# A change to a kernel

A Trainium2 kernel in raw Bass. Each change is traced through the code before it is run; then its result is given, and at the end why.

## The inputs

From the reference program:

~~~python
D_MODEL = 1024
BATCH = 1
SEQ = 256
DEPTH = 2
HEAD_DIM = 64
ROPE_THETA = 500000.0
ROPE_FRAC = 4
EPS = 1e-6
Q_BLOCK = 128
A_WIDTH = D_MODEL // 2
A_GROUPS = 4
A_GDIM = A_WIDTH // A_GROUPS
A_CHUNK = 128
B_HEADS = 8
B_QK_DIM = 32
B_V_DIM = 2 * B_QK_DIM
B_WIDTH = B_HEADS * B_V_DIM
C_WIDTH = D_MODEL // 2
C_KERNEL = 31
D_HEADS = 8
D_KV_GROUPS = 2
D_WIDTH = D_HEADS * HEAD_DIM
CMP_BLOCK = 32
CMP_STRIDE = 16
CMP_HIDDEN = 2 * HEAD_DIM
SLC_BLOCK = 64
SLC_TOPK = 16
WINDOW = 512
MEM_TOKENS = 256
M_HEADS = 4
M_WIDTH = M_HEADS * HEAD_DIM
MIX_WIDTH = A_WIDTH + B_WIDTH + M_WIDTH
EVEN_SPLITS = (A_WIDTH, A_WIDTH, A_WIDTH,
               2 * B_HEADS * B_QK_DIM, 2 * B_HEADS * B_QK_DIM, B_WIDTH, B_WIDTH,
               M_WIDTH, M_WIDTH)
ODD_SPLITS = (C_WIDTH, C_WIDTH, C_WIDTH,
              D_WIDTH, 6 * D_KV_GROUPS * HEAD_DIM, 3 * D_HEADS, D_WIDTH,
              M_WIDTH, M_WIDTH)
EVEN_IN = sum(EVEN_SPLITS)
ODD_IN = sum(ODD_SPLITS)
DEPTH_2 = 1
def setup_inputs(seed=0):
    out = dict(first_inputs(seed))
    for name, value in second_inputs(seed + 1).items():
        if name != "x":
            out[name + "_2"] = value
    return out
def setup_inputs(seed=0):
    import zlib
    import numpy as np
    out = dict(_drawn_inputs(seed))
    spreads = {}
    factors = {'mem_norm': 8.0,
     'l0_a_vnorm': 5.371,
     'l0_b_qnorm': 3.176,
     'l0_b_knorm': 3.023,
     'l0_b_lk1': 3.407,
     'l0_b_lq2': 200.0,
     'l0_b_subln': 3.843,
     'l0_m_qnorm': 8.0,
     'l0_m_knorm': 8.0,
     'l1_c_conv_b': 4.896,
     'l1_c_norm': 3.642,
     'l1_d_qnorm': 8.0,
     'l1_d_knorm': 8.0,
     'l1_d_cmp_pos_k': 21.539,
     'l1_d_cmp_pos_v': 31.072,
     'l1_m_qnorm': 8.0,
     'l1_m_knorm': 8.0,
     'norm1_w_2': 4.024,
     'merge_gate_b_2': 8.0,
     'ret_gn_w_2': 21.809,
     'lru_conv_b_2': 20.762,
     'lru_b_r_2': 49.715,
     'lru_b_i_2': 41.483,
     'norm2_w_2': 13.13,
     'ffn_conv_b_2': 19.313,
     'norm_f_w_2': 22.813}
    for name, (base, spread) in spreads.items():
        noise = np.random.default_rng([zlib.crc32(name.encode()), seed]).standard_normal(out[name].shape)
        drawn = base * np.exp(spread * noise) if base else spread * noise
        out[name] = __import__('jax').numpy.asarray(drawn.astype(out[name].dtype))
    for name, factor in factors.items():
        out[name] = (out[name] * factor).astype(out[name].dtype)
    return out
~~~

## The kernel

This version passes the check below. Parts that the changes do not touch are left out, as marked.

~~~python
from contextlib import ExitStack
import numpy as np
import concourse.bass as bass
from concourse import mybir
F32 = mybir.dt.float32
F32R = mybir.dt.float32r
I32 = mybir.dt.int32
ALU = mybir.AluOpType
ACT = mybir.ActivationFunctionType
AX_X = mybir.AxisListType.X
P = 128
S = 256
T = S // P
D = 1024
KT = D // P
CH = 512
HC = CH // 2
# ... lines 18 to 22 left out
WHOLE_SLOTS = 2 * SPLIT_SLOTS - 1
LEAD = 2
# ... lines 25 to 32 left out
N_CMP = 15
# ... lines 34 to 47 left out
    for name, width in spec:
# ... lines 49 to 51 left out
L0_FILL = ["a_v", "a_u", "a_g", "b_g"]
L1_FILL = ["c_b", "c_a", "c_g", "d_g"]
# ... lines 54 to 65 left out
class Ring:
    def __init__(self, full, free, names):
        self.full, self.free, self.names = full, free, names
        self.index = {n: i for i, n in enumerate(names)}
        self.after = {}
        assert len(self.index) == len(names)
    def slot(self, name):
        return self.index[name] % len(self.full)
    def claim(self, eng, name):
        turn = self.index[name] // len(self.full)
        if turn > 0:
            eng.wait_ge(self.free[self.slot(name)], turn)
    def arrived(self, eng, name):
        eng.wait_ge(self.full[self.slot(name)], self.index[name] // len(self.full) + 1)
    def read(self, eng, name):
        eng.wait_ge(self.free[self.slot(name)], self.index[name] // len(self.full) + 1)
    def filled(self, ins, name):
        ins.then_inc(self.full[self.slot(name)], 1)
    def freed(self, ins, name, eng):
        ins.then_inc(self.free[self.slot(name)], 1)
        self.read(eng, name)
class Milestones:
    def __init__(self, sem, names):
        self.sem, self.names, self.done = sem, names, 0
    def mark(self, ins, name, eng):
        assert self.names[self.done] == name, (self.names[self.done], name)
        self.done += 1
        ins.then_inc(self.sem, 1)
        eng.wait_ge(self.sem, self.done)
    def wait(self, eng, name):
        eng.wait_ge(self.sem, self.names.index(name) + 1)
class Chain:
    def __init__(self, eng, sem):
        self.eng, self.sem, self.count = eng, sem, 0
# ... lines 100 to 102 left out
        self.eng.wait_ge(self.sem, self.count)
class Unit:
    def __init__(self, kind, head, sub=0):
# ... lines 106 to 112 stand in the diff
            self.keys, self.blocks = (P, S), [(0, 0), (1, 0), (1, 1)]
        else:
            self.keys, self.blocks = (S, S), [(0, 0), (0, 1), (1, 0), (1, 1)]
        self.width = sum(self.keys)
    def seg(self, t):
        return slice(self.keys[0] * t, self.keys[0] * t + self.keys[t])
    def cols(self, t, kb):
# ... lines 120 to 126 stand in the diff
def pieces_at(i, n):
    before = fill_after(i - 1, n) // KT if i else 0
# ... lines 129 to 152 left out
def build(nc, early_d, late_d, positions_d, x_d, mem_d, blocks_d, out_d):
# ... lines 154 to 158 left out
    with ExitStack() as ctx:
        def sb(name, shape, dt=F32):
            return ctx.enter_context(nc.sbuf_tensor(name, shape, dt))
        def sem(name):
            return ctx.enter_context(nc.semaphore(name))
        x = sb("x", [P, T, D])
        h_rows = sb("h_rows", [P, T, D])
        rows = sb("rows", [P, T, 4096])
# ... lines 167 to 178 left out
        mkv = attention[:, 0:2048].rearrange("p (l t n) -> p l t n", l=2, t=T)
        mk_t = attention[:, 2048:3072].rearrange("p (l a s) -> p l a s", l=2, a=2)
        mq_t = attention[:, 3072:3584].rearrange("p (a s) -> p a s", a=2)
# ... lines 182 to 189 left out
        q_t = sb("q_t", [P, 4, S])
        k_t = sb("k_t", [P, 4, S])
        logits = sb("logits", [P, 3, 512])
        gate_tmp = logits[:, 2, :].rearrange("p (t n) -> p t n", t=T)
        probs_t = sb("probs_t", [P, 2, 512])
        scratch = sb("scratch", [P, 1024])
        rope_tmp = sb("rope_tmp", [P, 4, P])
        sumsq = sb("sumsq", [P, 64])
        x_sums = sb("x_sums", [P, 6, T])
        coef = sb("coef", [P, T])
# ... lines 200 to 207 stand in the diff
        gates = sb("gates", [P, T, 24])
        conv_in = [rows[:, f // 2, (f % 2) * (S + 30):(f % 2 + 1) * (S + 30)] for f in range(4)]
# ... lines 210 to 212 left out
        hid = sb("hid", [P, 2, 2 * N_CMP])
        kvc = sb("kvc", [P, 2, 2, 64])
        kc_rows = logits[:, 1, 0:256].rearrange("p (g c d) -> p g c d", g=2, d=64)
# ... lines 216 to 228 stand in the diff
            return rows[:, i // 2, c0 + 512 * (i % 2):c0 + 512 * (i % 2 + 1)]
        ident = E("ident")
        ws_masked = E("a_ws_t")
        loaded = {n: sem(f"{n}_loaded") for n in ("early", "mem", "x", "positions", "late")}
# ... lines 233 to 239 left out
        src_full = Milestones(sem("src_full"), ["cmp", "xc", "lru_y"] + [f"mix{i}" for i in range(4)]
                              + [f"ffn{j}" for j in range(2 * FFN_STEPS)])
        src_lo = Milestones(sem("src_lo"), src_full.names[1:])
        src_hi = Milestones(sem("src_hi"), SRC)
        proj = Ring([sem(f"proj_full{i}") for i in range(2)], [sem(f"proj_free{i}") for i in range(2)], proj_names())
# ... lines 245 to 258 stand in the diff
        NORMS = [("mem", 2), ("x0", 2), ("mk0", 8), ("q", 32), ("k", 32), ("mq0", 8), ("a_v", 8),
                 ("y_b", 16), ("x1", 2), ("dq", 16), ("mk1", 8), ("dk", 8), ("kc", 2), ("mq1", 8), ("y_c", 2), ("x2", 2), ("gn0", 4), ("gn1", 4),
                 ("x3", 2), ("final", 2)]
        mean_ready = Milestones(sem("mean_ready"), [n for n, _ in NORMS])
        rstd_ready = Milestones(sem("rstd_ready"), [n for n, _ in NORMS])
        squares = Milestones(sem("squares"), ["mem", "x0", "x1", "x2", "x3", "final"])
        lam_dots = sem("lam_dots")
        lam_exp = sem("lam_exp")
        gate_m = Milestones(sem("gate_m"), [0, 1])
        fill_act = Milestones(sem("fill_act"), [(0, k, p) for p in range(8) for k in (("square", "tanh") if p < 4 else ("tanh",))] +
                              [(1, "tanh", p) for p in range(4, 8)])
        fill_poly = Milestones(sem("fill_poly"), [(0, p) for p in range(4)])
        ws_ready = sem("ws_ready")
        rest_done = sem("rest_done")
        x_ready = Milestones(sem("x_ready"), ["x1", "x2", "x3", "final"])
        gates_tanh = sem("gates_tanh")
        hid_tanh = Milestones(sem("hid_tanh"), ["k", "v"])
# ... lines 276 to 305 left out
        def slot_left(eng, part):
            if part > 0:
                last = max(j for j in whole_done if j % WHOLE_SLOTS == part - 1)
                eng.wait_ge(*whole_done[last])
# ... lines 310 to 320 left out
        pv_after = {}
# ... lines 322 to 327 left out
        def _(pe):
# ... lines 329 to 337 left out
            def ends(half, sem_, value):
# ... lines 339 to 344 left out
            def fill(ring, mm, name):
                ring.filled(mm, name)
                ring.after[name] = level()
# ... lines 348 to 401 left out
            def out_rest(layer):
# ... lines 403 to 406 left out
                for c in range(4):
                    ring, bank = out_ring(c)
                    use = (f"out{layer}", c)
                    ring.claim(pe, use)
                    for t in range(T):
                        for k in range(2):
                            mm = products(psum[:, bank + ring.slot(use), t * HC:(t + 1) * HC],
# ... lines 414 to 416 left out
                mm.then_inc(rest_done, 1)
                ends(half, rest_done, layer + 1)
            def out_project(layer, early_k, turn_others):
                late_k = [k for k in range(KT) if k not in early_k]
                def add(c, ks):
                    ring, bank = out_ring(c)
                    use = (f"out{layer}", c)
                    w = half_view(use)
                    for t in range(T):
                        for k in ks:
                            mm = products(psum[:, bank + ring.slot(use), t * HC:(t + 1) * HC],
# ... lines 428 to 437 left out
                add(0, late_k)
                add(1, late_k)
# ... lines 440 to 467 stand in the diff
            normed.wait(pe, "mem")
            for j in range(4):
                turn_pair(f"mem{j}", lambda a, t: rows[:, t, (2 * j + a) * P:(2 * j + a + 1) * P])
# ... lines 471 to 488 left out
            normed.wait(pe, "mq0")
# ... lines 490 to 493 left out
            chunk_read(pe, "kv0")
            def operands0(u):
# ... lines 496 to 527 stand in the diff
                xpose.claim(pe, f"z{t}")
                for g in range(4):
                    mm = nc.tensor.matmul(psum[:, XPOSE_BANK + xpose.slot(f"z{t}"), g * P:(g + 1) * P],
# ... lines 531 to 555 left out
            normed.wait(pe, "dq")
# ... lines 557 to 559 left out
            src_full.wait(pe, "cmp")
# ... lines 561 to 582 left out
            for c in range(2):
                mm = nc.tensor.transpose(psum[:, XPOSE_BANK + xpose.slot("hid_t"), c * 2 * N_CMP:(c + 1) * 2 * N_CMP],
# ... lines 585 to 588 left out
            for c in range(2):
                for g in range(2):
                    at = (2 * c + g) * 64
                    mm = nc.tensor.matmul(psum[0:N_CMP, XPOSE_BANK + xpose.slot("kvc"), at:at + 64],
# ... lines 593 to 597 left out
            for g in range(2):
                mm = nc.tensor.transpose(psum[:, XPOSE_BANK + xpose.slot("kc"), g * 16:(g + 1) * 16],
                                         kc_rows[0:16, g].rearrange("p a d -> p (a d)"), ident[0:16, 0:16])
            fill(xpose, mm, "kc")
            normed.wait(pe, "mq1")
# ... lines 603 to 605 left out
            chunk_read(pe, "dkv2")
            def operands1(u):
# ... lines 608 to 621 stand in the diff
                for f in range(4):
                    mm = nc.tensor.transpose(psum[:, XPOSE_BANK + xpose.slot(f"yc{t}"), f * P:(f + 1) * P],
# ... lines 624 to 719 left out
            def ffn_down(i):
                for h in range(2):
# ... lines 722 to 731 left out
                    mm.then_inc(down_done, 1)
# ... lines 733 to 740 left out
        def _(sp):
            sp.dma_start(rows[:, :, 0:D], mem_d.rearrange("(t p) d -> p t d", p=P)).then_inc(loaded["mem"], 16)
# ... lines 743 to 760 left out
        def _(act):
            link = Chain(act, act_chain)
            split = [0]
            def split_to(n):
                while split[0] < min(n, len(HALVES)):
                    j = split[0]
                    if j >= SPLIT_SLOTS:
                        act.wait_ge(*half_done[j - SPLIT_SLOTS])
                    else:
                        slot_left(act, 2 * j)
                    for q in (2 * j, 2 * j + 1):
                        act.wait_ge(quarter_landed[q % RAW_SLOTS], 16 * (q // RAW_SLOTS + 1))
                        nc.scalar.activation(split_part(w_hi, q), raw[:, q % RAW_SLOTS, :],
                                             ACT.Copy).then_inc(w_hi_ready, 1)
                    split[0] += 1
            def arrive(ring, name):
                split_to(ring.after[name] + LEAD)
                ring.arrived(act, name)
            def settle(ring, name):
                split_to(ring.after[name] + LEAD)
                ring.read(act, name)
            def bank_of(use):
                return psum[:, PROJ_BANK + proj.slot(use), :]
            def source_hi(name, dst, gain):
# ... lines 785 to 788 left out
                else:
                    for a in range(2):
                        ins = nc.scalar.activation(dst[:, a, :], bank[:, a * S:(a + 1) * S], ACT.Copy,
                                                   scale=gain[:, a:a + 1])
                src_hi.mark(ins, name, act)
            def source(name, dst, gain):
                arrive(xpose, name)
                bank = psum[:, XPOSE_BANK + xpose.slot(name), :]
                if isinstance(gain, float):
                    ins = nc.scalar.activation(dst, bank.rearrange("p (a s) -> p a s", a=2), ACT.Copy, scale=gain)
                else:
                    for a in range(2):
                        ins = nc.scalar.activation(dst[:, a, :], bank[:, a * S:(a + 1) * S], ACT.Copy,
                                                   scale=gain[:, a:a + 1])
# ... lines 803 to 812 left out
            def square_sums(name, src):
                for t in range(T):
                    ins = nc.scalar.activation(act_tmp[:, :, :].rearrange("p a n -> p (a n)"), src[:, t, 0:D], ACT.Square,
                                               accum_out=x_sums[:, squares.done, t:t + 1])
# ... lines 817 to 819 left out
            def copy_chunk(name, dst, cols=(HC, HC)):
                for half in range(2):
                    arrive(proj, (name, half))
                    c = slice(half * HC, half * HC + cols[half])
                    proj.freed(nc.scalar.activation(
                        dst[:, :, c], bank_of((name, half)).rearrange("p (t n) -> p t n", t=T)[:, :, 0:cols[half]],
                        ACT.Copy), (name, half), act)
            def unit_exp(i, u):
# ... lines 828 to 839 stand in the diff
                    split_to(pv_after[i - 2] + LEAD)
                    act.wait_ge(pv_done, i - 1)
                n = len(u.blocks) * P
                keys = min(P, u.keys[0])
                xpose.freed(nc.scalar.activation(probs_t[0:keys, i % 2, 0:n],
                                                 psum[0:keys, XPOSE_BANK + xpose.slot(("unit", i)), 0:n], ACT.Copy),
                            ("unit", i), act)
            act.wait_ge(loaded["mem"], 16)
            square_sums("mem", rows)
            act.wait_ge(loaded["x"], 16)
            square_sums("x0", x)
            act.wait_ge(loaded["early"], 16)
            even_sources("mem", mem_t[0], E("mem_norm"))
# ... lines 853 to 859 left out
            nc.scalar.activation(lam_tmp[:, 2:4], lam_tmp[:, 0:2], ACT.Exp).then_inc(lam_exp, 1)
# ... lines 861 to 866 left out
            def fill_half(layer, p, name, gelu):
# ... lines 868 to 879 left out
                else:
                    fill_act.mark(nc.scalar.activation(act_tmp[:, p % 2, :], src, ACT.Tanh, scale=0.5),
                                  (layer, "tanh", p), act)
            def fill_tanh(layer, p):
# ... lines 884 to 890 stand in the diff
                        unit_exp(base + i, units[i])
                        for p in pieces_at(i, n):
                            gelu = layer == 0 and p < 4
                            fill_half(layer, p, (fill[p // 2], p % 2), gelu)
                            if gelu:
# ... lines 896 to 911 stand in the diff
            x_ready.wait(act, "x1")
            square_sums("x1", x)
# ... lines 914 to 918 left out
            nc.scalar.activation(gates[:, :, :], rows[:, :, 1280:1304], ACT.Tanh, scale=0.5).then_inc(gates_tanh, 1)
            act.wait_ge(gates_tanh, 1)
            for j, name in enumerate("kv"):
                arrive(xpose, f"hid_{name}")
                hid_tanh.mark(nc.scalar.activation(act_tmp[0:2 * N_CMP, j, 0:P],
                                                   psum[0:2 * N_CMP, XPOSE_BANK + xpose.slot(f"hid_{name}"), 0:P],
# ... lines 925 to 933 stand in the diff
            nc.scalar.activation(act_tmp[:, :, :], rows[:, :, 3584:4096], ACT.Tanh, scale=0.5).then_inc(yc_tanh, 1)
            act.wait_ge(yc_tanh, 1)
# ... lines 936 to 949 left out
            nc.scalar.activation(lam_exp_in[:, :], lam_exp_in[:, :], ACT.Exp).then_inc(lam_neg_exp, 1)
# ... lines 951 to 982 left out
            nc.scalar.activation(rows[:, :, 3072:4096], rows[:, :, 3072:4096], ACT.Sqrt, scale=0.25).then_inc(lru_root, 1)
# ... lines 984 to 993 left out
            for b in range(2):
                for half in range(2):
# ... lines 996 to 1000 left out
                    nc.scalar.activation(act_tmp[:, n % 2, :], bank_of(use), ACT.Tanh, scale=0.5).then_inc(g_tanh, 1)
# ... lines 1002 to 1024 left out
            for i in range(FFN_STEPS):
                for half in range(2):
# ... lines 1027 to 1029 left out
                    nc.scalar.activation(part, part, ACT.Gelu_apprx_tanh).then_inc(conv_gelu, 1)
# ... lines 1031 to 1040 left out
        def _(vec):
# ... lines 1042 to 1044 left out
            def split_to(n):
                split[0] = max(split[0], min(n, len(HALVES)))
            def arrive(ring, name):
                split_to(ring.after[name] + LEAD)
                ring.arrived(vec, name)
            def settle(ring, name):
                split_to(ring.after[name] + LEAD)
                ring.read(vec, name)
# ... lines 1053 to 1086 left out
            def spread(ap, shape, axis):
                return ap.unsqueeze(axis).broadcast_to(shape)
            def scale_from(name, sums, count, factor=1.0):
                n = mean_ready.names.index(name)
                width = NORMS[n][1]
# ... lines 1092 to 1109 left out
            def rope(src, cos, sin, half, tmp=None):
                p, a, g, d = src.shape
                shape = [p, a, g, half]
# ... lines 1113 to 1118 left out
                V.tensor_tensor(tmp[2], x1, s_, ALU.mult)
                link(V.tensor_tensor(tmp[3], x2, c, ALU.mult))
                link(V.tensor_tensor(x1, tmp[0], tmp[1], ALU.subtract))
# ... lines 1122 to 1134 stand in the diff
                r = scale_from(name, x_sums[:, squares.names.index(name), :], D)
                for t in range(T):
# ... lines 1137 to 1162 left out
            V.tensor_tensor(ws[0], ws[1], spread(E("tril_t"), [P, 4, P], 1), ALU.mult).then_inc(ws_ready, 1)
# ... lines 1164 to 1180 left out
            for j, (name, c0, gain, dst) in enumerate((("q", 1536, "b_qnorm", q_t), ("k", 2048, "b_knorm", k_t))):
                chunk_settled("b_" + name)
                v = heads(rows, c0, 16, 32)
# ... lines 1184 to 1228 stand in the diff
                if gelu:
                    fill_act.wait(vec, (layer, "square", p))
                    link(V.tensor_scalar(tmp, tmp, GELU_A, 1.0, ALU.mult, ALU.add))
# ... lines 1232 to 1244 stand in the diff
                    extra(i)
            FILL0_COL = {"a_v": 512, "a_u": 0, "a_g": 1024, "b_g": 3072}
            def piece0(p):
                name, t = L0_FILL[p // 2], p % 2
                fill_piece(0, p, (name, t), rows[:, :, FILL0_COL[name] + HC * t:FILL0_COL[name] + HC * (t + 1)], p < 4)
                if p == 1:
                    chunk_settled("a_v")
                    normed.mark(grouped_norm("a_v", heads(rows, 512, 4, P),
                                             E("a_vnorm").rearrange("p (g d) -> p g d", d=P), 0.5), "a_v", vec)
# ... lines 1254 to 1263 stand in the diff
                arrive(xpose, f"z{t}")
                for g in range(4):
# ... lines 1266 to 1268 left out
                xpose.freed(ins, f"z{t}", vec)
            for t in range(T):
# ... lines 1271 to 1277 stand in the diff
                        "y_b", vec)
            source("yb0_1", y_whole[0][:, 6:8, :], 0.5 * (1.0 - LAM_INIT))
            def residual(layer):
                for c in range(4):
                    ring, bank = out_ring(c)
                    use = (f"out{layer}", c)
                    arrive(ring, use)
                    part = x[:, :, c * HC:(c + 1) * HC]
# ... lines 1286 to 1294 left out
            dq = heads(rows, 0, 8, 64)
# ... lines 1296 to 1299 left out
            bank = psum[:, XPOSE_BANK + xpose.slot("cmp"), :]
            for g in range(2):
                for jh in range(2):
                    at = g * S + 16 * jh
                    ins = V.tensor_tensor(cmp_blocks[:, jh, g], bank[:, at:at + 240].rearrange("p (n j) -> p n j", j=16),
                                          spread(E("cmp_pos")[:, 16 * jh:16 * jh + 16], [P, N_CMP, 16], 1), ALU.add)
# ... lines 1306 to 1312 stand in the diff
            link(rope(dk, E("cos1"), E("sin1"), 8))
            for t in range(T):
                pair = rows[:, t, 3072:3584].rearrange("p (g c d) -> p g c d", c=2, d=64)
# ... lines 1316 to 1323 left out
            first = gates[:, :, 0:24:3]
# ... lines 1325 to 1350 left out
            xpose.freed(V.tensor_copy(kc_t[:, :, :].rearrange("p g n -> p (g n)"),
                                      psum[:, XPOSE_BANK + xpose.slot("kc"), 0:32]), "kc", vec)
# ... lines 1353 to 1359 stand in the diff
                    return
                if name == "c_a":
# ... lines 1362 to 1383 left out
            conv = conv_steps()
            def extra1(i):
# ... lines 1386 to 1394 stand in the diff
            for f in range(4):
                ins = V.tensor_scalar(conv_out[:, f, :], conv_out[:, f, :], 0.5, E("conv_b")[:, f:f + 1],
                                      ALU.mult, ALU.add)
            normed.mark(ins, "conv", vec)
            for t in range(T):
                arrive(xpose, f"yc{t}")
                xpose.freed(V.tensor_copy(rows[:, t, 3584:4096], psum[:, XPOSE_BANK + xpose.slot(f"yc{t}"), :]),
# ... lines 1402 to 1409 stand in the diff
            yc = heads(rows, 3584, 1, 512)
            grouped_norm("y_c", yc, E("c_norm")).then_inc(yc_normed, 1)
# ... lines 1412 to 1611 left out
        def _(pool):
            link = Chain(pool, pool_chain)
            split = [0]
            def split_to(n):
                while split[0] < min(n, len(HALVES)):
                    j = split[0]
                    for q in (2 * j, 2 * j + 1):
                        pool.wait_ge(w_hi_ready, q + 1)
                        if j < SPLIT_SLOTS:
                            slot_left(pool, 2 * j + 1)
                        lo, full, hi = split_part(w_lo, q), raw[:, q % RAW_SLOTS, :], split_part(w_hi, q)
                        for c in range(0, QUARTER, LO_COLS):
                            at = slice(c, c + LO_COLS)
                            ins = nc.gpsimd.tensor_tensor(lo[:, at], full[:, at], hi[:, at].bitcast(F32), ALU.subtract)
                        ins.then_inc(w_lo_ready, 1)
                    split[0] += 1
            link(nc.gpsimd.memset(minus_half[:, :], -0.5))
            def conv_steps():
                products_ = rope_tmp[:, :, :].rearrange("p (b a) s -> p b (a s)", b=2)
                for tap in range(31):
# ... lines 1632 to 1636 left out
                    elif tap == 30:
                        nc.gpsimd.tensor_tensor(dst, dst, part, ALU.add).then_inc(conv_sums, 1)
# ... lines 1639 to 1670 left out
    ends = 16 * np.arange(N_CMP) + 31
# ... lines 1672 to 1766 left out
~~~

## The check

Each version is built for the chip and then run in the instruction-level simulator with its race detector on. The run must end, and the outputs must be finite and agree with the reference within bounds. A version can fail by a data race, a semaphore race, a deadlock, NaN or inf, wrong values, a read of memory that it has not written, or a refusal by the build. The simulator fills memory that was never written with NaN and refuses most reads of bytes that still belong to an earlier tile.

## Change 1, to the kernel above

~~~diff
--- before.py
+++ after.py
@@ -106,7 +106,6 @@
         self.kind, self.head, self.sub = kind, head, sub
         self.causal = kind in ("diff", "slc", "win")
         self.k_rows = 32 if kind == "diff" else 64
-        self.scale = float(self.k_rows) ** -0.5
         if kind == "cmp":
             self.keys, self.blocks = (16, 16), [(0, 0), (1, 0)]
         elif self.causal:
@@ -120,7 +119,8 @@
         at = self.keys[0] * t + P * kb
         return slice(at, at + min(P, self.keys[t]))
 UNITS0 = [Unit("mem", h) for h in range(4)] + [Unit("diff", h, m) for h in range(8) for m in range(2)]
-UNITS1 = [Unit("mem", h) for h in range(4)] + [Unit(k, h) for h in range(8) for k in ("cmp", "slc", "win")]
+UNITS1 = [Unit("mem", h) for h in range(4)] + [Unit(k, h + j) for h in range(0, 8, 2) for k in ("cmp", "slc", "win")
+                                               for j in range(2)]
 FILL_MM = 4 * T * KT
 def fill_after(i, n):
     return min(FILL_MM, FILL_MM * (i + 1) // n)
@@ -200,8 +200,8 @@
         mean_sq = sb("mean_sq", [P, 2, 64])
         rstd = sb("rstd", [P, 2, 64])
         minus_half = sb("minus_half", [P, 64])
-        neg_max = sb("neg_max", [P, 2, T])
-        row_sum = sb("row_sum", [P, 2, T])
+        neg_max = sb("neg_max", [P, 4, T])
+        row_sum = sb("row_sum", [P, 4, T])
         row_inv = sb("row_inv", [P, T])
         row_scale = sb("row_scale", [P, T])
         lam_tmp = sb("lam_tmp", [P, 8])
@@ -216,13 +216,15 @@
         kc_t = sb("kc_t", [P, 2, 16])
         act_tmp = sb("act_tmp", [P, 2, 512])
         psum = ctx.enter_context(nc.psum_tensor("psum", [P, 8, 512], F32))
-        PROJ_BANK, SCORE_BANK, XPOSE_BANK, OUT_BANK = 0, 2, 4, 6
+        PROJ_BANK, SCORE_BANK, XPOSE_BANK, OUT_BANK = 0, 2, 5, 7
         def E(name, rows_=P):
             at, width = e_at[name]
             return early[0:rows_, at:at + width]
         def L(name):
             at, width = l_at[name]
             return late[:, at:at + width]
+        def out_tile(i):
+            return psum[:, OUT_BANK, 128 * (i % 4):128 * (i % 4 + 1)].rearrange("p (t d) -> p t d", t=T)
         def tile_of(c0, f):
             return rows[:, f // 4, c0 + S * (f % 4):c0 + S * (f % 4 + 1)]
         def pair_of(c0, i):
@@ -245,14 +247,11 @@
         xpose = Ring([sem(f"xpose_full{i}") for i in range(2)], [sem(f"xpose_free{i}") for i in range(2)],
                      xpose_names())
         n_units = len(UNITS0) + len(UNITS1)
-        score = Ring([sem(f"score_full{i}") for i in range(2)], [sem(f"score_free{i}") for i in range(2)],
+        score = Ring([sem(f"score_full{i}") for i in range(3)], [sem(f"score_free{i}") for i in range(3)],
                      list(range(len(UNITS0))) + [("out0", 2), ("out0", 3)] + list(range(len(UNITS0), n_units))
                      + [("out1", 2), ("out1", 3)] + list(range(n_units, n_units + RET_HEADS)))
         logits_ready = sem("logits_ready")
-        exp_done = sem("exp_done")
-        probs_ready = sem("probs_ready")
-        pv_done = sem("pv_done")
-        heads_out = Milestones(sem("heads_out"), ["mem0", "diff", "mem1", "nsa"])
+        pv_done, pv_taken = sem("pv_done"), sem("pv_taken")
         normed = Milestones(sem("normed"), ["mem", "x0", "mk0", "q", "k", "mq0", "a_v", "y_m0", "y_a0", "y_b",
                                                "x1", "dq", "mk1", "dk", "hid", "kc", "mq1", "conv", "y_m1",
                                                "y_d", "y_c", "x2", "rq", "rk", "g_ret", "x3"])
@@ -440,28 +439,32 @@
                 for c in range(2, 4):
                     begin((f"out{layer}", c))
                     add(c, [*early_k, *late_k])
-            def unit_scores(i, u, q, k):
-                score.claim(pe, i)
+            def pair_scores(i, pair, operands):
+                for j in range(2):
+                    score.claim(pe, i + j)
                 for t in range(T):
-                    mm = nc.tensor.matmul(psum[:, SCORE_BANK + score.slot(i), u.seg(t)],
-                                          q[:, t * P:(t + 1) * P], k[:, 0:u.keys[t]], start=True, stop=True)
-                fill(score, mm, i)
+                    for j, u in enumerate(pair):
+                        q, k = operands(u)[0:2]
+                        mm = nc.tensor.matmul(psum[:, SCORE_BANK + score.slot(i + j), u.seg(t)],
+                                              q[:, t * P:(t + 1) * P], k[:, 0:u.keys[t]], start=True, stop=True)
+                        if t == T - 1:
+                            fill(score, mm, i + j)
             def unit_turn(i, u):
-                pe.wait_ge(probs_ready, i + 1)
+                score.read(pe, i)
                 xpose.claim(pe, ("unit", i))
                 bank = psum[:, XPOSE_BANK + xpose.slot(("unit", i)), :]
                 for n, (t, kb) in enumerate(u.blocks):
                     rows_ = u.cols(t, kb).stop - u.cols(t, kb).start
                     mm = nc.tensor.transpose(bank[0:rows_, n * P:(n + 1) * P], logits[:, i % 3, u.cols(t, kb)], ident)
                 fill(xpose, mm, ("unit", i))
-            def unit_values(i, u, v, col, first, last):
+            def unit_values(i, u, v):
                 xpose.read(pe, ("unit", i))
+                if i >= 4:
+                    pe.wait_ge(pv_taken, i - 3)
                 for n, (t, kb) in enumerate(u.blocks):
                     ends = n + 1 == len(u.blocks) or u.blocks[n + 1][0] != t
-                    mm = nc.tensor.matmul(psum[:, OUT_BANK + t, col:col + 64],
-                                          probs_t[0:v(kb).shape[0], i % 2, n * P:(n + 1) * P],
-                                          v(kb), start=(first and kb == 0), stop=(last and ends),
-                                          skip_group_check=True)
+                    mm = nc.tensor.matmul(out_tile(i)[:, t, :], probs_t[0:v(kb).shape[0], i % 2, n * P:(n + 1) * P],
+                                          v(kb), start=kb == 0, stop=ends, skip_group_check=True)
                 mm.then_inc(pv_done, 1)
                 pv_after[i] = level()
             pe.wait_ge(loaded["early"], 16)
@@ -496,32 +499,29 @@
                 if u.kind == "mem":
                     r, j = 64 * (u.head % 2), u.head // 2
                     return (mq_t[r:r + 64, j, :], mk_t[r:r + 64, 0, j, :],
-                            lambda kb: mkv[:, 0, kb, 256 + 64 * u.head:320 + 64 * u.head], 64 * u.head, True, True)
+                            lambda kb: mkv[:, 0, kb, 256 + 64 * u.head:320 + 64 * u.head])
                 r, j = 32 * ((2 * u.head + u.sub) % 4), u.head // 2
                 return (q_t[r:r + 32, j, :], k_t[r:r + 32, j, :],
-                        lambda kb: rows[:, kb, 2560 + 64 * u.head:2624 + 64 * u.head], 64 * u.head,
-                        u.sub == 0, u.sub == 1)
-            def layer_units(units, base, operands, fill, group_starts):
+                        lambda kb: rows[:, kb, 2560 + 64 * u.head:2624 + 64 * u.head])
+            def layer_units(units, base, operands, fill):
                 filler = (s for name in fill for t in range(T)
                           for s in (features_piece if name in ("c_a", "c_b") else rows_piece)(name, t, h_whole))
                 n = len(units)
                 issued = 0
-                unit_scores(base, units[0], *operands(units[0])[0:2])
+                pair_scores(base, units[0:2], operands)
                 for i in range(n + 2):
-                    if i + 1 < n:
-                        unit_scores(base + i + 1, units[i + 1], *operands(units[i + 1])[0:2])
                     while issued < fill_after(i, n):
                         next(filler, None)
                         issued += 1
                     if 1 <= i <= n:
                         unit_turn(base + i - 1, units[i - 1])
+                    if i % 2 == 1 and i + 1 < n:
+                        pair_scores(base + i + 1, units[i + 1:i + 3], operands)
                     if i >= 2:
-                        if i - 2 in group_starts:
-                            heads_out.wait(pe, group_starts[i - 2])
-                        unit_values(base + i - 2, units[i - 2], *operands(units[i - 2])[2:])
+                        unit_values(base + i - 2, units[i - 2], operands(units[i - 2])[2])
                 for _ in filler:
                     pass
-            layer_units(UNITS0, 0, operands0, L0_FILL, {4: "mem0"})
+            layer_units(UNITS0, 0, operands0, L0_FILL)
             pe.wait_ge(ws_ready, 1)
             normed.wait(pe, "a_v")
             for t in range(T):
@@ -608,14 +608,14 @@
                 r, g = 64 * (u.head % 2), u.head // 4
                 if u.kind == "mem":
                     return (mq_t[r:r + 64, u.head // 2, :], mk_t[r:r + 64, 1, u.head // 2, :],
-                            lambda kb: mkv[:, 1, kb, 256 + 64 * u.head:320 + 64 * u.head], 64 * u.head, True, True)
+                            lambda kb: mkv[:, 1, kb, 256 + 64 * u.head:320 + 64 * u.head])
                 if u.kind == "cmp":
                     k, v = kc_t[r:r + 64, g, :], lambda kb: kvc[0:16, 1, g, :]
                 else:
                     j = 2 * (u.kind == "win") + g
                     k, v = k_t[r:r + 64, j, :], lambda kb: rows[:, kb, 1024 + 64 * j:1024 + 64 * (j + 1)]
-                return q_t[r:r + 64, u.head // 2, :], k, v, 64 * u.head, u.kind == "cmp", u.kind == "win"
-            layer_units(UNITS1, len(UNITS0), operands1, L1_FILL, {0: "diff", 4: "mem1"})
+                return q_t[r:r + 64, u.head // 2, :], k, v
+            layer_units(UNITS1, len(UNITS0), operands1, L1_FILL)
             normed.wait(pe, "conv")
             for t in range(T):
                 xpose.claim(pe, f"yc{t}")
@@ -828,12 +828,11 @@
                 split_to(score.after[i] + LEAD - 1)
                 act.wait_ge(logits_ready, i + 1)
                 for t in range(T):
-                    ins = nc.scalar.activation(logits[:, i % 3, u.seg(t)], logits[:, i % 3, u.seg(t)], ACT.Exp,
-                                               bias=neg_max[:, i % 2, t:t + 1], scale=-1.0,
-                                               accum_out=row_sum[:, i % 2, t:t + 1])
-                ins.then_inc(exp_done, 1)
+                    ins = nc.scalar.activation(logits[:, i % 3, u.seg(t)], psum[:, SCORE_BANK + score.slot(i), u.seg(t)],
+                                               ACT.Exp, bias=neg_max[:, i % 4, t:t + 1], scale=-1.0,
+                                               accum_out=row_sum[:, i % 4, t:t + 1])
+                score.freed(ins, i, act)
                 split_to(score.after[i] + LEAD)
-                act.wait_ge(exp_done, i + 1)
             def unit_evac(i, u):
                 arrive(xpose, ("unit", i))
                 if i >= 2:
@@ -884,7 +883,7 @@
                 fill_poly.wait(act, (layer, p))
                 fill_act.mark(nc.scalar.activation(act_tmp[:, p % 2, :], act_tmp[:, p % 2, :], ACT.Tanh, scale=GELU_C),
                               (layer, "tanh", p), act)
-            def layer_units(layer, units, base, fill, groups):
+            def layer_units(layer, units, base, fill):
                 n = len(units)
                 for i in range(n + 2):
                     if i < n:
@@ -896,16 +895,7 @@
                                 fill_tanh(layer, p)
                     if 1 <= i <= n:
                         unit_evac(base + i - 1, units[i - 1])
-                    for last, name, dst, width in groups:
-                        if i == last + 2:
-                            split_to(pv_after[base + last] + LEAD)
-                            act.wait_ge(pv_done, base + last + 1)
-                            for t in range(T):
-                                ins = nc.scalar.activation(dst(t), psum[:, OUT_BANK + t, 0:width], ACT.Copy)
-                            heads_out.mark(ins, name, act)
-            layer_units(0, UNITS0, 0, L0_FILL,
-                        [(3, "mem0", lambda t: rows[:, t, 3584:3840], 256),
-                         (19, "diff", lambda t: rows[:, t, 1536:2048], 512)])
+            layer_units(0, UNITS0, 0, L0_FILL)
             source("ym0", h_whole[0][:, 0:2, :], 0.5)
             source("ya0_0", y_whole[0][:, 0:2, :], 0.25)
             source("yb0_0", y_whole[0][:, 4:6, :], 0.5 * (1.0 - LAM_INIT))
@@ -925,9 +915,7 @@
                                                    ACT.Tanh, scale=0.5), name, act)
             copy_chunk("m_qg1", rows[:, :, 1536:2048])
             gate_m.mark(nc.scalar.activation(gate_tmp[:, :, :], rows[:, :, 1792:2048], ACT.Tanh, scale=0.5), 1, act)
-            layer_units(1, UNITS1, len(UNITS0), L1_FILL,
-                        [(3, "mem1", lambda t: rows[:, t, 1536:1792], 256),
-                         (27, "nsa", lambda t: rows[:, t, 3072:3584], 512)])
+            layer_units(1, UNITS1, len(UNITS0), L1_FILL)
             source("ym1", h_whole[0][:, 0:2, :], 0.5)
             source("yb1_0", y_whole[0][:, 4:6, :], 0.5)
             act.wait_ge(yc_normed, 1)
@@ -1122,13 +1110,13 @@
                 return V.tensor_tensor(x2, tmp[2], tmp[3], ALU.add)
             def heads(base, c0, g, d):
                 return base[:, :, c0:c0 + g * d].rearrange("p t (g d) -> p t g d", d=d)
-            def turn_in(name, dst, gain=None):
+            def turn_in(name, dst, factor=None):
                 arrive(xpose, name)
                 src = psum[:, XPOSE_BANK + xpose.slot(name), :].rearrange("p (a s) -> p a s", a=2)
-                if gain is None:
+                if factor is None:
                     ins = V.tensor_copy(dst, src)
                 else:
-                    ins = V.tensor_tensor(dst, src, spread(gain, [P, 2, S], 2), ALU.mult)
+                    ins = V.tensor_scalar(dst, src, factor, None, ALU.mult)
                 xpose.freed(ins, name, vec)
             def norm_rows(name, src, dst):
                 squares.wait(vec, name)
@@ -1184,45 +1172,46 @@
                 link(grouped_norm(name, v, E(gain)))
                 normed.mark(rope(v, E("cos0"), E("sin0"), 4), name, vec)
                 for j in range(2):
-                    turn_in(f"{name}{j}", dst[:, 2 * j:2 * j + 2, :])
+                    turn_in(f"{name}{j}", dst[:, 2 * j:2 * j + 2, :], -32 ** -0.5 if name == "q" else None)
             chunk_settled("m_qg0")
             normed.mark(grouped_norm("mq0", heads(rows, 3584, 4, 64), E("m0_qnorm")), "mq0", vec)
             gate_m.wait(vec, 0)
             link(V.scalar_tensor_tensor(rows[:, :, 3840:4096], gate_tmp[:, :, :], 1.0, rows[:, :, 3840:4096],
                                         ALU.add, ALU.mult))
-            turn_in("mq0", mq_t[:, :, :])
-            def unit_logits(i, u):
+            turn_in("mq0", mq_t[:, :, :], -64 ** -0.5)
+            def unit_max(i, u):
                 arrive(score, i)
-                if i >= 3:
-                    arrive(xpose, ("unit", i - 3))
-                src = psum[:, SCORE_BANK + score.slot(i), 0:u.width]
-                e = logits[:, i % 3, 0:u.width]
-                if u.kind == "mem":
-                    ins = V.tensor_scalar(e, src, -u.scale, None, ALU.mult)
-                else:
-                    mask = E("cmp_mask") if u.kind == "cmp" else E("causal")
-                    ins = V.scalar_tensor_tensor(e, src, -u.scale, mask, ALU.mult, ALU.add)
-                score.freed(ins, i, vec)
-                settle(score, i)
+                bank = psum[:, SCORE_BANK + score.slot(i), :]
+                if u.kind == "cmp":
+                    link(V.tensor_tensor(bank[:, 0:u.width], bank[:, 0:u.width], E("cmp_mask"), ALU.add))
+                elif u.causal:
+                    corners = [v.rearrange("p (b k) -> p b k", k=P)[:, 0:3:2, :] for v in (bank[:, 0:3 * P], E("causal"))]
+                    link(V.tensor_tensor(corners[0], corners[0], corners[1], ALU.add))
                 if u.keys[0] == u.keys[1]:
-                    ins = V.tensor_reduce(neg_max[:, i % 2, :], e.rearrange("p (t k) -> p t k", t=T), AX_X, ALU.min)
+                    ins = V.tensor_reduce(neg_max[:, i % 4, :], bank[:, 0:u.width].rearrange("p (t k) -> p t k", t=T),
+                                          AX_X, ALU.min)
                 else:
                     for t in range(T):
-                        ins = V.tensor_reduce(neg_max[:, i % 2, t:t + 1], logits[:, i % 3, u.seg(t)], AX_X, ALU.min)
+                        ins = V.tensor_reduce(neg_max[:, i % 4, t:t + 1], bank[:, u.seg(t)], AX_X, ALU.min)
                 ins.then_inc(logits_ready, 1)
                 vec.wait_ge(logits_ready, i + 1)
-            def unit_probs(i, u, factor):
-                vec.wait_ge(exp_done, i + 1)
+            def unit_out(i, u, dst, factor, first):
+                score.read(vec, i)
                 w = row_inv
-                link(V.reciprocal(row_inv[:, :], row_sum[:, i % 2, :]))
+                link(V.reciprocal(row_inv[:, :], row_sum[:, i % 4, :]))
                 if factor is not None:
                     link(V.tensor_tensor(row_scale[:, :], row_inv[:, :], factor, ALU.mult))
                     w = row_scale
-                for t in range(T):
-                    e = logits[:, i % 3, u.seg(t)]
-                    ins = V.tensor_scalar(e, e, w[:, t:t + 1], None, ALU.mult)
-                ins.then_inc(probs_ready, 1)
-                vec.wait_ge(probs_ready, i + 1)
+                vec.wait_ge(pv_done, i + 1)
+                part = dst[:, :, 64 * u.head:64 * (u.head + 1)]
+                if first:
+                    ins = V.tensor_tensor(part, out_tile(i), spread(w[:, :], [P, T, 64], 2), ALU.mult)
+                else:
+                    for t in range(T):
+                        ins = V.scalar_tensor_tensor(part[:, t], out_tile(i)[:, t, :], w[:, t:t + 1], part[:, t],
+                                                     ALU.mult, ALU.add)
+                ins.then_inc(pv_taken, 1)
+                vec.wait_ge(pv_taken, i + 1)
             def fill_piece(layer, p, name, dst, gelu):
                 src = by_tokens(bank_of(name))
                 tmp = by_tokens(act_tmp[:, p % 2, :])
@@ -1232,13 +1221,13 @@
                     fill_poly.mark(V.tensor_tensor(tmp, tmp, src, ALU.mult), (layer, p), vec)
                 fill_act.wait(vec, (layer, "tanh", p))
                 proj.freed(V.scalar_tensor_tensor(dst, tmp, 1.0, src, ALU.add, ALU.mult), name, vec)
-            def layer_units(layer, units, base, fill, factor, piece, extra):
+            def layer_units(layer, units, base, place, piece, extra):
                 n = len(units)
-                for i in range(n + 2):
+                for i in range(n + 3):
                     if i < n:
-                        unit_logits(base + i, units[i])
-                    if 1 <= i <= n:
-                        unit_probs(base + i - 1, units[i - 1], factor(units[i - 1]))
+                        unit_max(base + i, units[i])
+                    if i >= 3:
+                        unit_out(base + i - 3, units[i - 3], *place(units[i - 3]))
                     if i < n:
                         for p in pieces_at(i, n):
                             piece(p)
@@ -1254,10 +1243,11 @@
                 if p == 5:
                     chunk_settled("a_g")
                     link(V.tensor_tensor(rows[:, :, 0:512], rows[:, :, 0:512], rows[:, :, 1024:1536], ALU.mult))
-            layer_units(0, UNITS0, 0, L0_FILL, lambda u: coef[:, :] if (u.kind, u.sub) == ("diff", 1) else None,
-                        piece0, lambda i: None)
-            split_to(pv_after[len(UNITS0) - 1] + LEAD)
-            heads_out.wait(vec, "mem0")
+            def place0(u):
+                if u.kind == "mem":
+                    return rows[:, :, 3584:3840], None, True
+                return rows[:, :, 1536:2048], coef[:, :] if u.sub == 1 else None, u.sub == 0
+            layer_units(0, UNITS0, 0, place0, piece0, lambda i: None)
             normed_ym = V.tensor_tensor(rows[:, :, 3840:4096], rows[:, :, 3584:3840], rows[:, :, 3840:4096], ALU.mult)
             normed.mark(normed_ym, "y_m0", vec)
             for t in range(T):
@@ -1271,7 +1261,6 @@
                 settle(xpose, f"z{t}")
             normed.mark(V.memset(lam_tmp[:, 7:8], 0.0), "y_a0", vec)
             source("ya0_1", y_whole[0][:, 2:4, :], 0.25)
-            heads_out.wait(vec, "diff")
             o = heads(rows, 1536, 8, 64)
             link(grouped_norm("y_b", o, E("b_subln")))
             normed.mark(V.tensor_tensor(rows[:, :, 3072:3584], rows[:, :, 3072:3584], rows[:, :, 1536:2048], ALU.mult),
@@ -1306,7 +1295,7 @@
             xpose.freed(ins, "cmp", vec)
             src_full.mark(V.memset(lam_tmp[:, 7:8], 0.0), "cmp", vec)
             for j in range(2):
-                turn_in(f"dq{j}", q_t[:, 2 * j:2 * j + 2, :])
+                turn_in(f"dq{j}", q_t[:, 2 * j:2 * j + 2, :], -64 ** -0.5)
             memory_keys(1)
             dk = heads(rows, 768, 4, 64)
             link(grouped_norm("dk", dk, E("d_knorm")))
@@ -1353,7 +1342,7 @@
             gate_m.wait(vec, 1)
             link(V.scalar_tensor_tensor(rows[:, :, 1792:2048], gate_tmp[:, :, :], 1.0, rows[:, :, 1792:2048],
                                         ALU.add, ALU.mult))
-            turn_in("mq1", mq_t[:, :, :])
+            turn_in("mq1", mq_t[:, :, :], -64 ** -0.5)
             def piece1(p):
                 name, t = L1_FILL[p // 2], p % 2
                 if name == "c_b":
@@ -1386,9 +1375,12 @@
                 if i >= CONV_FROM:
                     for _ in range(2 * len(CONV_VECTOR)):
                         next(conv, None)
-            layer_units(1, UNITS1, len(UNITS0), L1_FILL,
-                        lambda u: None if u.kind == "mem" else
-                        gates[:, :, 3 * u.head + ("cmp", "slc", "win").index(u.kind)], piece1, extra1)
+            def place1(u):
+                if u.kind == "mem":
+                    return rows[:, :, 1536:1792], None, True
+                kind = ("cmp", "slc", "win").index(u.kind)
+                return rows[:, :, 3072:3584], gates[:, :, 3 * u.head + kind], kind == 0
+            layer_units(1, UNITS1, len(UNITS0), place1, piece1, extra1)
             for _ in conv:
                 pass
             vec.wait_ge(conv_sums, 1)
@@ -1402,8 +1394,6 @@
                             f"yc{t}", vec)
             normed.mark(V.tensor_tensor(rows[:, :, 1792:2048], rows[:, :, 1536:1792], rows[:, :, 1792:2048], ALU.mult),
                         "y_m1", vec)
-            split_to(pv_after[n_units - 1] + LEAD)
-            heads_out.wait(vec, "nsa")
             normed.mark(V.tensor_tensor(rows[:, :, 2560:3072], rows[:, :, 2560:3072], rows[:, :, 3072:3584], ALU.mult),
                         "y_d", vec)
             source("yb1_1", y_whole[0][:, 6:8, :], 0.5)
~~~

### Trace

1. Hunks in order.
- `Unit.scale` removed; `UNITS1` reordered into head pairs.
- `neg_max`, `row_sum` grow to 4 slots.
- Banks: proj 0-1, score 2-4, xpose 5-6, out 7. `out_tile(i)` is 128 columns of bank 7 at `128*(i%4)`.
- `score` ring gets 3 slots; `exp_done`, `probs_ready`, `heads_out` go; `pv_taken` is new.
- PE: `pair_scores`; `unit_turn` waits `score.read`; `unit_values` writes `out_tile(i)`; loop reordered.
- ACT: `unit_exp` reads the score bank and frees it; group evacuation removed.
- Vector: `turn_in` takes a factor; `unit_max` masks in PSUM; `unit_out` reads `out_tile(i)`; loop runs `n + 3` trips; `place0`, `place1`.

2. Score ring arithmetic. Names 0..19 have index i, slot i%3, turn i//3. `("out0",2)` and `("out0",3)` take indices 20 and 21, so unit 20 has index 22, slot 1. All score accesses in the printed lines go through `score.slot`, and `logits` uses `i % 3` on both ACT and PE, so the offset is consistent. Whether `out_ring` and the retention part suit the new bank numbers is decided in lines left out.

3. Are two row tiles now writing one score bank? In `pair_scores` units i and i+1 use different partition rows (`r = 64 * (u.head % 2)`) and neighbouring slots, so their banks differ. A bank's next user comes after `score.claim`, which waits for the ACT exp, itself behind the earlier matmuls' fill. The suspicion closes on that claim.

4. Does the loop deadlock? PE order: scores(0,1); trip 1: turn(0), scores(2,3); trip 2: turn(1), values(0); trip 3: turn(2), scores(4,5), values(1).
- scores(2,3) claims unit 3 (slot 0, turn 1): `free[0] >= 1`, raised by exp(0), which needs only max(0).
- scores(4,5) needs exp(1) and exp(2); exp(2) needs max(2), which needs scores(2). All of these are earlier.
- General odd trip i: scores(i+1, i+2) needs exp(i-2) and exp(i-1). exp(i-1) needs max(i-1), Vector trip i-1, which follows out(i-5), needing values(i-5) from PE trip i-3.
- values(k) at PE trip k+2 needs `pv_taken >= k-3`, that is out(k-4) at Vector trip k-1, after max(k-1), issued by PE trip k-2 at the latest.
- ACT evac(i-1) needs turn(i-1) and `pv_done >= i-2`, values(i-3), PE trip i-1.
- n is 20 and 28, both even, so the last pair is issued at trip n-3 with `units[n-2:n]`.

No cycle appears among these waits; the filler pacing through `fill_after` depends partly on lines left out.

5. `logits[:, i % 3]` reuse. The removed `arrive(xpose, ("unit", i - 3))` guarded Vector's write against transpose i-3. The writer is now exp(i) on ACT. In ACT order, evac(i-3) runs at trip i-2 and starts with `arrive(xpose, ("unit", i))` for that unit, so turn(i-3) is complete before exp(i). `gate_tmp` (slot 2) is read by Vector under `link` before max(base), and `logits_ready` carries that order to exp. Both are ordered.

6. `neg_max`/`row_sum` slot `i % 4`. max(i) overwrites what exp(i-4) read; Vector did `score.read(vec, i-4)` in out(i-4) at trip i-1. exp(i) overwrites `row_sum` read by the linked reciprocal in out(i-4), which precedes max(i) and its `logits_ready`. Can `score.read(vec, i)` be met late by a larger count? It is a `>=` wait on a rising counter with one increment per turn, so the value i//3+1 is reached first by exp(i).

7. Score bank sharing. PE write, then `arrive(score, i)`, Vector mask and reduce, then `logits_ready`, ACT read, then `freed`, and PE claim. The three engines take turns on the bank. The Vector write is fp32, with one PSUM tensor input in effect read and rewritten in place and the mask in SBUF, which is legal. The causal corners are blocks 0 and 2 of the 384 columns, the two diagonal blocks.

8. Values. q carries `-32 ** -0.5` or `-64 ** -0.5`, which parse as negative scales, so the bank holds the negated scaled logits as `e` did before. Normalising after the PV product is linear. In the new `UNITS1` order each head meets cmp (`first`) before slc and win. Accumulation flags: `start=kb == 0` clears bits for the whole bank, but each group (t) finishes before the next begins in PE order, and the bytes of older tiles stay, so sums survive.

9. Bank 7: who keeps PE and Vector apart? All four `out_tile` slots lie in `psum[:, OUT_BANK, ...]`, on all 128 partitions.
- Vector reads `out_tile(i)` after `vec.wait_ge(pv_done, i + 1)`.
- PE writes `out_tile(i)` after `xpose.read(pe, ("unit", i))` and, for `i >= 4`, `pe.wait_ge(pv_taken, i - 3)`.
- First trips: values(0) raises `pv_done` to 1. Vector trip 3 reads columns 0-127 in out(0). PE trip 3 runs values(1) into columns 128-255. Its waits are evac(1), exp(2) through turn(2), and exp(1), exp(2) through the claims. These trace back to max(2), Vector trip 2, before out(0). values(1) has no `pv_taken` wait, since 1 < 4.
- In the other direction, out(0) follows max(3) (scores issued at PE trip 1) and waits for `pv_done >= 1` only, not 2. If a fill piece on Vector depends on PE work, that work is filler at the head of PE trip 2 or 3, ahead of values(1).
- So out(0) and values(1) have no order either way.
- Middle trip: values(10) waits `pv_taken >= 7`, out(6). out(9) waits `pv_done >= 10`, values(9). values(10) in slot 2 and out(9) in slot 1 are unordered.
- Last: values(47) waits out(43); out(46) waits `pv_done >= 47`, values(46). This pair is unordered too.

The `pv_taken` wait protects the same columns only. The Trainium skill, page "PSUM — Partial Sum Buffer", states that two engines on one bank and quadrant collide even at disjoint columns, raising an error and returning wrong reads, and that guarding must go by bank and quadrant, not address. The removed scheme did guard by bank: ACT waited `pv_done` for the group's last unit, and PE waited `heads_out` before the next group.

10. Remaining places. Destinations `rows[..., 3584:3840]` and `1536:1792` held mq rows, whose transposes finished before `turn_in("mq0")` or `turn_in("mq1")` on Vector. `1536:2048` in layer 0 held q, consumed likewise. The consumers after the loop are on Vector behind `vec.wait_ge(pv_taken, i + 1)`, which replaces the `heads_out` waits. Within `unit_out` the two `scalar_tensor_tensor` calls touch different `t`, and each has one PSUM input.

11. Weighing. The deadlock, semaphore and value checks close on printed lines. The fault that remains is step 9: a TensorE write and a VectorE read of bank 7, same quadrants, with no semaphore path between them. It is present for every unit from the pair out(0), values(1) in layer 0. The open point is whether the detector judges by bank or by byte, since the columns are disjoint. The unseen users of `OUT_BANK` come later in the run and rank below. The forecast is a PSUM bank conflict reported as a data race.

Verdict before the run: it fails with a data race (chance of passing: 30 in 100).

### Result

The version failed with a data race.

~~~text
PsumBankConflict: PSUM bank conflict (core 0): DVE READ(psum) and the earlier PE WRITE(psum) both use PSUM bank 7, partitions 0-31, and nothing orders them: the earlier instruction is PE instruction #271 and engine DVE is only synchronized with PE instructions through #254.
Prior Instruction I-388 :  PE Matmult out=[dt.float32@psum_set+3776:[[4096, 128], [1, 64]]] in=[dt.float32@attention_set+320:[[3584, 128], [1, 64]], dt.float32@probs_t_set+768:[[1024, 128], [1, 128]]] start_tensor_calc=True stop_tensor_calc=False tile_size=(128, 128) tile_position=(0, 0) 
Current Instruction I-7594 : DVE TensorTensor wait:S[pv_done]>=1 out=[dt.float32@rows_set+3584:[[8192, 128], [4096, 2], [1, 64]]] in=[dt.float32@psum_set+3584:[[4096, 128], [1, 128]], dt.float32@row_inv_set:[[2, 128], [1, 2], [0, 64]]] op=AluOpType.mult  update:S[pv_taken]++1
~~~

## Trying a fix

Step 9 of the trace found this fault: the DVE TensorTensor with `pv_done` >= 1 is out(0), and PE #271 is values(1), beyond the #254 known to DVE. With all eight banks assigned, a repair must make PE wait for the preceding unit's Vector read, `pv_taken` >= i.

~~~diff
--- before.py
+++ after.py
@@ -460,6 +460,6 @@
             def unit_values(i, u, v):
                 xpose.read(pe, ("unit", i))
-                if i >= 4:
-                    pe.wait_ge(pv_taken, i - 3)
+                if i >= 1:
+                    pe.wait_ge(pv_taken, i)
                 for n, (t, kb) in enumerate(u.blocks):
                     ends = n + 1 == len(u.blocks) or u.blocks[n + 1][0] != t
~~~

values(i) now follows out(i-1), and out(i) still follows values(i), so bank 7 alternates between PE and DVE. The new risk is a cycle: values(k) at PE trip k+2 waits for out(k-1), behind max(k+2), whose scores were issued by PE trip k+1. The fill pieces likely need only earlier PE work. Left-out convolution waits, other users of bank 7 and a hidden race in `rows` are the remaining risks; a pass is more likely. Chance of passing: 76 in 100.

The patched version passed the check.

The run confirms that the new wait orders bank 7 without a deadlock under the check; the patched version was not run on a chip. It cures the fault and keeps the change, but gives up overlap of a unit's value matmuls with Vector's read of the preceding unit. "a repair must make PE wait" is too strong: a layout with two score banks and two output banks, as before the change, would let neighbouring units write different banks, so that PE need not wait for the preceding unit's read. The forecast guessed at left-out fill and convolution waits.

## Why change 1 failed

The rule that decides the case is in the Trainium skill, page "PSUM — Partial Sum Buffer": two engines on one bank and quadrant collide even at disjoint columns. Before the change, `pv_done` for a group's last unit and `heads_out` kept the engines apart by bank. A chip would be harmed too: collision error and wrong reads whenever the two overlap (not run).

The trace in hindsight. Step 9 decided it, naming out(0) against values(1) in bank 7. Step 4's counts hold on recount: max(i-1) at Vector trip i-1 follows trip i-2, whose `unit_out` is out(i-5). Step 6's value i//3+1 holds for units 0 to 19; units 20 to 47 have ring index i+2, so `score.read` waits for (i+2)//3+1, and the step's conclusion stands. The row formula in step 3 holds for the memory units and the units of layer 1; the `diff` units use `r = 32 * ((2 * u.head + u.sub) % 4)`, so the two units of a pair still differ in rows and the step's conclusion stands. Steps 2 and 4 flagged `out_ring` and filler pacing as left out. The first result settles step 11's doubt: the detector judges by bank and quadrant, not by byte.

To carry over. When a ring of matmul output tiles is packed into column slices of one PSUM bank, check that every access by VectorE or ScalarE, read or write, is ordered against the accesses of every other engine to all the other slices that share a 32-partition quadrant with it, not only against reuse of its own slice.
